# A change to a kernel

A Trainium2 kernel in raw Bass. Each change is traced through the code before it is run; then its result is given, and at the end why.

## The inputs

From the reference program:

~~~python
D_MODEL = 1024
BATCH = 1
SEQ = 256
DEPTH = 1
MEM_LEN = 256
HEAD_DIM = 64
N_HEADS = D_MODEL // HEAD_DIM
N_KV_GROUPS = 4
HEADS_PER_GROUP = N_HEADS // N_KV_GROUPS
CMP_BLOCK = 32
CMP_STRIDE = 16
SEL_BLOCK = 64
SEL_TOP_N = 16
WINDOW = 512
Q_BLOCK = 128
SEL_Q_CHUNK = 16
CONV_CH = D_MODEL
CONV_WIDTH = 31
X_HEADS = 4
X_HEAD_DIM = D_MODEL // X_HEADS
D_FF = int(math.ceil(8 * D_MODEL / 3 / 256)) * 256
REL_BUCKETS = 32
REL_MAX_DIST = 128
EPS = 1e-6
SPLIT_SIZES = (
    2 * CONV_CH,
    N_HEADS * HEAD_DIM,
    N_KV_GROUPS * HEAD_DIM,
    N_KV_GROUPS * HEAD_DIM,
    N_KV_GROUPS * HEAD_DIM,
    N_KV_GROUPS * HEAD_DIM,
    N_KV_GROUPS * HEAD_DIM,
    N_KV_GROUPS * HEAD_DIM,
    3 * N_HEADS,
    D_MODEL,
    D_MODEL,
)
N_IN = sum(SPLIT_SIZES)
SPLIT_POINTS = tuple(int(v) for v in np.cumsum(SPLIT_SIZES)[:-1])
D_MIX = D_MODEL
D_A = D_MIX // 2
D_B = D_MIX - D_A
A_GROUPS = 8
A_GROUP_DIM = D_A // A_GROUPS
CHUNK = 128
B_HEADS = 8
N_KEYS = 128
def setup_inputs(seed=0):
    out = dict(first_inputs(seed))
    for name, value in second_inputs(seed + 1).items():
        if name != "x":
            out[name + "_2"] = value
    return out
def setup_inputs(seed=0):
    import zlib
    import numpy as np
    out = dict(_drawn_inputs(seed))
    spreads = {}
    factors = {'norm_mix_g': 3.104,
     'conv_ln_g': 2.726,
     'norm_x_g': 6.649,
     'ln_v_g_2': 10.55,
     'ln_v_b_2': 9.861,
     'b_spatial_2': 10.412,
     'out_norm_a_g_2': 10.774,
     'out_norm_b_g_2': 10.305,
     'norm2_g_2': 9.936,
     'final_norm_g_2': 8.178,
     'conv_dw_b': 3.234,
     'conv_ln_b': 4.726,
     'norm_ffn_g': 4.305}
    for name, (base, spread) in spreads.items():
        noise = np.random.default_rng([zlib.crc32(name.encode()), seed]).standard_normal(out[name].shape)
        drawn = base * np.exp(spread * noise) if base else spread * noise
        out[name] = __import__('jax').numpy.asarray(drawn.astype(out[name].dtype))
    for name, factor in factors.items():
        out[name] = (out[name] * factor).astype(out[name].dtype)
    return out
~~~

## The kernel

This version passes the check below. Parts that the changes do not touch are left out, as marked.

~~~python
from contextlib import ExitStack
import math
import numpy as np
import concourse.bass as bass
from concourse import mybir
F32 = mybir.dt.float32
F32R = mybir.dt.float32r
U32 = mybir.dt.uint32
ALU = mybir.AluOpType
ACT = mybir.ActivationFunctionType
AX = mybir.AxisListType.X
# ... lines 12 to 17 stand in the diff
EPS = 1e-6
NEG = -1e30
MAX_FLOOR = -1e29
G, R, HD = 4, 4, 64
NH = G * R
CONV_W = 31
CMP_BLOCK, CMP_STRIDE = 32, 16
NCMP = (S - CMP_BLOCK) // CMP_STRIDE + 1
XH, XHD = 4, 256
FC = 22
H2, HD2 = 8, 64
PH, TOPK, NK = 8, 16, 128
NEXP = 128
# ... lines 31 to 38 stand in the diff
for _name, _n in STAGES:
    FIRST[_name] = UNITS
    UNITS += _n
(G_MIX, G_X, G_FFN, G_FINAL, G_NORM1, G_NORM2, CONV_B, CONV_LNG, CONV_LNB, G_OUT2, G_BOTH) = range(11)
def build(nc, stream, xT_d, memT_d, cols_d, dw_d, onehot_d, relb_d, pos_d, w1_d, w2_d, ident_d, iota_d,
          lnv_d, rope_d, wsT_d, bs_d, lc_d, skT_d, fg_d, out_d):
    ctx = ExitStack()
    with ctx:
        def sb(name, shape, dt=F32):
            return ctx.enter_context(nc.sbuf_tensor(name, shape, dt))
        def sem(name):
            return ctx.enter_context(nc.semaphore(name))
        raw = sb("ring_raw", [P, RING, D])
        w_hi = sb("ring_hi", [P, RING, D], F32R)
        w_lo = sb("ring_lo", [P, RING, D], F32R)
        a_hi = sb("operand_hi", [P, KC, S], F32R)
        a_lo = sb("operand_lo", [P, KC, S], F32R)
        h_hi = sb("hidden_hi", [P, 2, S], F32R)
        h_lo = sb("hidden_lo", [P, 2, S], F32R)
        arena = sb("arena", [P, P * S])
        ident = sb("ident", [P, P])
        ones = sb("ones_mean", [P, P])
        cols = sb("gain_columns", [P, 11, KC])
# ... lines 62 to 69 left out
        def at(offset, *dims):
            n = int(np.prod(dims))
            v = arena[:, offset:offset + n]
            if len(dims) == 2:
                v = v.rearrange("p (a b) -> p a b", a=dims[0])
            elif len(dims) == 3:
                v = v.rearrange("p (a b c) -> p a b c", a=dims[0], b=dims[1])
            elif len(dims) == 4:
                v = v.rearrange("p (a b c d) -> p a b c d", a=dims[0], b=dims[1], c=dims[2])
            return v
        xT = at(0, KC, S)
        hf = at(2048, KC, S)
        sq = at(4096, KC, S)
        cacc = at(6144, KC, S)
        qT = at(8192, KC, S)
        kcT, vcT, ksT, kwT = (at(10240 + 512 * n, 2, S) for n in range(4))
        vrows = at(12288, TT, 512)
# ... lines 87 to 102 stand in the diff
        mean2 = at(32546, KC, 2)
        gate = at(6144, 2, S)
        onehot = at(6144, 512)
        relb = at(6656, NH)
        brow = at(6688, 512)
        pT = at(4096, 2, 2, 384)
        pcT = at(5632, 2, S)
        xprob = at(29936, 2, 512)
        xpT = at(4096, 2, 512)
        ua, va = at(6144, TT, 512), at(7168, TT, 512)
# ... lines 113 to 143 left out
        wall = at(0, P, S)
        tile_hot = act2[:].rearrange("p q (t i) -> p q t i", t=TB)
        fin = at(0, TT, D)
# ... lines 147 to 153 stand in the diff
        unit_done = sem("unit_done")
        bank_free = [sem(f"bank_free{b}") for b in range(8)]
        act_seq, dve_seq, pool_seq = sem("act_seq"), sem("dve_seq"), sem("pool_seq")
        consts_in, const2_in, lnv_in = sem("consts_in"), sem("const2_in"), sem("lnv_in")
        x_in, mem_in = sem("x_in"), sem("mem_in")
        onehot_in = sem("onehot_in")
        w1_in = sem("w1_in")
        init = sem("init")
        norm_sq = sem("norm_sq")
# ... lines 163 to 168 left out
        opnd_hi = sem("opnd_hi")
        opnd_ready = sem("opnd_ready")
        brow_done = sem("brow_done")
# ... lines 172 to 178 stand in the diff
        scores = sem("scores")
        biased = sem("biased")
        exped = sem("exped")
        scale_ready = sem("scale_ready")
        scaled = sem("scaled")
        probsT = sem("probsT")
        attended = sem("attended")
# ... lines 186 to 190 left out
        y_ready = sem("y_ready")
# ... lines 192 to 221 left out
        ehid_ready = sem("ehid_ready")
        fin_copy = sem("fin_copy")
        fin_out = sem("fin_out")
# ... lines 225 to 232 stand in the diff
        SQUARED = [1 + KC * (k - 1) for k in range(6)]
        uses, filled, base = [0] * 8, {}, {}
        def emptied(eng, name):
            b, n = filled[name]
            eng.wait_ge(bank_free[b], n)
        block = ctx.enter_context(nc.Block())
        @block.sync
        def _(sp):
            def load(u, slot, guarded):
                if guarded:
                    sp.wait_ge(lo_ready, u - RING + 1)
                src = stream[u] if isinstance(u, int) else stream[bass.ds(u, 1)].rearrange("a p n -> p (a n)")
                sp.dma_start(raw[:, slot, :], src).then_inc(landed[slot], 16)
# ... lines 246 to 258 left out
        def _(pe):
            def take(b, name=None):
                if uses[b]:
                    pe.wait_ge(bank_free[b], uses[b])
                uses[b] += 1
                if name is not None:
                    filled[name] = (b, uses[b])
            def drained(*banks):
                for b in banks:
                    pe.wait_ge(bank_free[b], uses[b])
            def unit(u):
                pe.wait_ge(lo_ready, u + 1)
# ... lines 271 to 276 left out
            def project_cols(u, b, name=None, first=None):
                s = u % RING
                unit(u)
                take(b, name)
                for c in range(KC):
                    c0 = slice(c * P, (c + 1) * P)
                    if first is not None:
                        chunk_ready(first, c)
                    m = three(bank[b][:, 0:S], w_hi[:, s, c0], w_lo[:, s, c0], a_hi[:, c, :], a_lo[:, c, :],
                              c == 0, c == KC - 1)
                m.then_inc(unit_done, 1)
            def project_rows(u0, b, name, first=None):
                for t in range(TT):
                    take(b + t, (name, t))
                for j in range(4):
                    s = (u0 + j) % RING
                    unit(u0 + j)
                    for k in range(2):
                        c = 2 * j + k
                        if first is not None:
                            chunk_ready(first, c)
                        n0 = slice(k * 512, (k + 1) * 512)
                        for t in range(TT):
                            t0 = slice(t * P, (t + 1) * P)
                            o = bank[b + t][:, :]
                            pe.matmul(o, a_hi[:, c, t0], w_hi[:, s, n0], start=c == 0, stop=False)
                            pe.matmul(o, a_hi[:, c, t0], w_lo[:, s, n0], start=False, stop=False)
                            m = pe.matmul(o, a_lo[:, c, t0], w_hi[:, s, n0], start=False, stop=c == KC - 1)
                    m.then_inc(unit_done, 1)
            def operand(k):
                if k in FROM_PSUM:
                    drained(4, 5, 6, 7)
                else:
                    pe.wait_ge(opnd_ready, READY[k])
            def norm(k, b=3):
                take(b, ("norm", k))
                for c in range(KC):
                    pe.wait_ge(norm_sq, SQUARED[k] + c + 1 if k else 1)
                    m = pe.matmul(bank[b][:, 0:S], ones[:], sq[:, c, :], start=c == 0, stop=c == KC - 1)
                m.then_inc(norm_sum, 1)
            def norm_cols(k, b):
                take(b, ("cols", k))
                for c in range(KC):
                    pe.wait_ge(norm_sq, SQUARED[k] + c + 1)
                    for t in range(TT):
# ... lines 322 to 378 stand in the diff
                return c, slice(s * HD, (s + 1) * HD), 2 * (c // 4) + s, c // 4
            def nsa_scores(hh):
                c, r, g, gp = head(hh)
                for b, kT in enumerate((ksT, kwT)):
# ... lines 383 to 391 left out
            def nsa_transposes(hh):
# ... lines 393 to 398 left out
                for t in range(TT):
                    m = pe.transpose(bank[6 + s][0:NCMP, t * P:(t + 1) * P], prob[:, s, 768 + t * NCMP:768 + (t + 1) * NCMP], ident[:])
                m.then_inc(probsT, 1)
            def nsa_values(hh):
# ... lines 403 to 410 stand in the diff
                    v0 = slice(b * 256 + g * HD, b * 256 + (g + 1) * HD)
                    pe.matmul(o[r, 0:S], vrows[:, 0, v0], pT[:, s, b, 0:S], start=b == 0, stop=False, skip_group_check=True)
                    pe.matmul(o[r, P:S], vrows[:, 1, v0], pT[:, s, b, S:S + P], start=False, stop=False, skip_group_check=True)
# ... lines 414 to 427 stand in the diff
                m = pe.matmul(bank[0][:, 0:S], ones[:], cacc[:, c, :], start=c == 0, stop=c == KC - 1)
            m.then_inc(conv_sum, 1)
            pe.wait_ge(conv_cent, 1)
            take(1, "cvar")
# ... lines 432 to 450 left out
            drained(4, 5, 6, 7)
# ... lines 452 to 650 left out
            def expert_down(u, slot, n, par, last=False):
                pe.wait_ge(lo_ready, u + 1)
                pe.wait_ge(ehid_ready, n + 1)
                for t in range(TT):
                    t0 = slice(t * P, (t + 1) * P)
                    for half in range(2):
                        n0 = slice(half * 512, (half + 1) * 512)
# ... lines 658 to 661 left out
                m.then_inc(unit_done, 1)
# ... lines 663 to 672 left out
                    expert_down(i * RING + (u0 + k), (u0 + k) % RING, i * RING + k, k % 2)
            for n in range(NEXP - RING, NEXP):
# ... lines 675 to 707 stand in the diff
                pool.wait_ge(exped, hh + 1)
                for b in range(3):
                    for t in range(TT):
                        n0, n1 = [(0, P), (P, 384)][t] if b < 2 else (t * NCMP, (t + 1) * NCMP)
                        v = prob[:, s, 384 * b + n0:384 * b + n1]
                        ins = pool.tensor_scalar(v, v, rinv[:, s, 2 * b + t:2 * b + t + 1], 1.0, ALU.mult, ALU.mult)
                ins.then_inc(scaled, 1)
            for h in range(XH):
                pool.wait_ge(xs_rinv, h + 1)
                emptied(pool, ("xs", h))
                for t in range(TT):
                    v = xprob[:, h % 2, t * S:(t + 1) * S]
                    ins = pool.tensor_scalar(v, v, rinv[:, h % 2, t:t + 1], 1.0, ALU.mult, ALU.mult)
                ins.then_inc(xs_scaled, 1)
            pool.wait_ge(norm_sum, 3)
            for dst, src in ((wsT, wsT_d), (rope, rope_d), (bs, bs_d), (lc, lc_d), (skT, skT_d), (iota, iota_d)):
                pool.dma_start(dst, src).then_inc(const2_in, 16)
            for n in range(2):
                pool.dma_start(lnv[:, n, :], lnv_d[n:n + 1, :].to_broadcast([P, 512])).then_inc(lnv_in, 16)
# ... lines 727 to 738 left out
            pool.dma_start(fg, fg_d.to_broadcast([P, D])).then_inc(fg_in, 16)
        @block.scalar
        def _(act):
# ... lines 742 to 747 left out
            def hi_to(n):
                for u in range(rounded[0], min(n, UNITS)):
                    hi(u, u % RING)
                rounded[0] = max(rounded[0], n)
            def after(ins):
                ins.then_inc(act_seq, 1)
                seq[0] += 1
                act.wait_ge(act_seq, seq[0])
            def from_unit(u):
                hi_to(u + RING)
                act.wait_ge(unit_done, u + 1)
            def copy_cols(name, n, dst, scale=1.0, func=ACT.Copy):
                from_unit(U[name] + n)
                b, _ = filled[(name, n)]
                act.activation(dst, bank[b][:, 0:S], func, scale=scale).then_inc(bank_free[b], 1)
            def copy_rows(name, first, dst, scale=1.0, func=ACT.Copy):
                from_unit(first + 3)
                for t in range(TT):
                    b, _ = filled[(name, t)]
                    act.activation(dst[t], bank[b][:, :], func, scale=scale).then_inc(bank_free[b], 1)
            def norm(k, b=3):
                act.wait_ge(norm_sum, k + 1)
                act.activation(std[:], bank[b][:, 0:S], ACT.Sqrt, bias=eps[:, 0:1]).then_inc(bank_free[b], 1)
            def squares(c):
                act.activation(sq[:, c, :], xT[:, c, :], ACT.Square).then_inc(norm_sq, 1)
# ... lines 773 to 779 left out
            def operand(k, source, ready, first=0, scale=None):
                hi_to(FIRST_USE[k] + RING - 1)
                act.wait_ge(unit_done, FIRST_USE[k]) if FIRST_USE[k] else None
                for c in range(KC):
                    ready(c)
                    act.activation(a_hi[:, c, :], source(c), ACT.Copy, scale=1.0 if scale is None else scale(c))\
                       .then_inc(opnd_hi, 1)
            def normed_operand(k, n):
                operand(k, lambda c: hf[:, c, :], lambda c: act.wait_ge(norm_out, KC * n + c + 1))
# ... lines 789 to 801 stand in the diff
                    emptied(act, ("uconv", 2 * (j - 2)))
                b, _ = filled[("uconv", 2 * j + 1)]
# ... lines 804 to 834 stand in the diff
                for b in range(3):
                    for t in range(TT):
                        n0, n1 = [(0, P), (P, 384)][t] if b < 2 else (t * NCMP, (t + 1) * NCMP)
                        v = prob[:, s, 384 * b + n0:384 * b + n1]
# ... lines 839 to 853 stand in the diff
                act.wait_ge(conv_ln, c + 1)
                act.activation(sq[:, c, :], hf[:, c, :], ACT.Silu, bias=cols[:, CONV_LNB, c:c + 1]).then_inc(conv_act, 1)
            operand(O_CONV, lambda c: sq[:, c, :], lambda c: act.wait_ge(conv_act, c + 1))
            hi_to(U["wout"] + RING - 1)
            operand(O_Y, lambda c: hf[:, c, :], lambda c: act.wait_ge(y_ready, c + 1))
# ... lines 859 to 861 left out
            def x_exp(h):
# ... lines 863 to 866 left out
                for t in range(TT):
                    ins = act.activation(xprob[:, s, t * S:(t + 1) * S], bank[s][:, t * S:(t + 1) * S], ACT.Exp,
                                         bias=mx[:, s, t:t + 1], accum_out=sums[:, s, t:t + 1])
                ins.then_inc(bank_free[s], 1)
            hi_to(U["xo"] + RING - 1)
            x_exp(0)
            for h in range(XH):
# ... lines 874 to 879 left out
                act.activation(xpT[:, s, :], bank[2 + s][:, :], ACT.Copy).then_inc(bank_free[2 + s], 1)
                for k in range(2):
# ... lines 882 to 884 left out
                    act.activation(a_hi[:, c, :], bank[b][:, 0:S], ACT.Copy).then_inc(opnd_hi, 1)
# ... lines 886 to 1047 left out
        def _(dve):
# ... lines 1049 to 1053 left out
            def lo_to(n):
                for u in range(split_done[0], min(n, UNITS)):
                    lo(u, u % RING)
                split_done[0] = max(split_done[0], n)
            def after(ins):
                ins.then_inc(dve_seq, 1)
                seq[0] += 1
                dve.wait_ge(dve_seq, seq[0])
            def from_unit(u):
                lo_to(u + RING)
                dve.wait_ge(unit_done, u + 1)
# ... lines 1065 to 1067 left out
            def normed(n, gain, dst):
                rstd(("norm", n))
                for c in range(KC):
                    dve.scalar_tensor_tensor(dst[:, c, :], xT[:, c, :], cols[:, gain, c:c + 1], std[:], ALU.mult, ALU.mult)\
                       .then_inc(norm_out, 1)
            def scaled_rest(k, gain):
                lo_to(FIRST_USE[k] + RING - 1)
                for c in range(KC):
                    dve.wait_ge(opnd_hi, KC * k + c + 1)
                    dve.scalar_tensor_tensor(a_lo[:, c, :], xT[:, c, :], cols[:, gain, c:c + 1], a_hi[:, c, :].bitcast(F32),
                                             ALU.mult, ALU.subtract).then_inc(opnd_ready, 1)
            def operand_rest(k, source):
                lo_to(FIRST_USE[k] + RING - 1)
                h0 = KC * k
                for c in range(KC):
                    dve.wait_ge(opnd_hi, h0 + c + 1)
                    dve.tensor_tensor(a_lo[:, c, :], source(c), a_hi[:, c, :].bitcast(F32), ALU.subtract)\
                       .then_inc(opnd_ready, 1)
            def residual(name):
                for j in range(KC):
                    from_unit(U[name] + j)
                    b, _ = filled[(name, j)]
# ... lines 1090 to 1145 stand in the diff
                if hh >= 2:
                    dve.wait_ge(probsT, hh - 1)
                for b in range(2):
                    for t in range(TT):
                        n0, n1 = ((0, P), (P, 384))[t]
                        ins = dve.tensor_tensor_reduce(prob[:, s, 384 * b + n0:384 * b + n1], bank[b][:, n0:n1],
                                                       bias[:, hh, P:S] if t == 0 else bias[:, hh, 0:S], 1.0, MAX_FLOOR,
                                                       ALU.add, ALU.max, mx[:, s, 2 * b + t:2 * b + t + 1])
                    ins.then_inc(bank_free[b], 1)
                for t in range(TT):
                    j0 = CMP_BLOCK - 1 + P * (1 - t)
                    ins = dve.tensor_tensor_reduce(prob[:, s, 768 + t * NCMP:768 + (t + 1) * NCMP],
# ... lines 1158 to 1163 left out
                dve.tensor_scalar(mx[:, s, :], mx[:, s, :], -1.0, None, ALU.mult).then_inc(biased, 1)
            def nsa_scale(hh):
                s = hh % 2
                dve.wait_ge(exped, hh + 1)
                after(dve.tensor_scalar(rinv[:, s, :], sums[:, s, :], 1e-30, None, ALU.max))
# ... lines 1169 to 1195 stand in the diff
               .then_inc(bank_free[0], 1)
            emptied(dve, "cmean")
            dve.tensor_tensor(hf, cacc, cacc, ALU.mult).then_inc(conv_cent, 1)
            dve.wait_ge(conv_var, 1)
            rstd("cvar")
# ... lines 1201 to 1206 stand in the diff
                b, _ = filled[("pw", j)]
                dve.tensor_tensor(cacc[:, j, :], bank[b][:, 0:S], gcon[:, j, :], ALU.mult).then_inc(bank_free[b], 1)
# ... lines 1209 to 1217 stand in the diff
            rstd(("norm", N_X))
            for j in range(8):
                from_unit(U["xq"] + j)
                b, _ = filled[("xq", j)]
                dve.scalar_tensor_tensor(qT[:, j, :], bank[b][:, 0:S], XHD ** -0.5, std[:], ALU.mult, ALU.mult)\
                   .then_inc(bank_free[b], 1)
            def x_max(h):
# ... lines 1225 to 1227 left out
                dve.tensor_scalar(mx[:, s, 0:TT], mx[:, s, 0:TT], -1.0, None, ALU.mult).then_inc(xs_max, 1)
            lo_to(U["xo"] + RING - 1)
            x_max(0)
            for h in range(XH):
# ... lines 1232 to 1238 left out
                for k in range(2):
                    c = 2 * h + k
                    dve.wait_ge(opnd_hi, KC * O_XO + c + 1)
# ... lines 1242 to 1248 left out
            def ffn_pre(u, par):
                dve.wait_ge(unit_done, u + 1)
# ... lines 1251 to 1531 left out
            for t in range(TT):
                dve.scalar_tensor_tensor(fin[:, t, :], fin[:, t, :], sums[:, 0, t:t + 1], fg, ALU.mult, ALU.mult).then_inc(fin_out, 1)
def c_units(w):
    k, n = w.shape
    return w.reshape(KC, P, n // P, P).transpose(2, 1, 0, 3).reshape(n // P, P, D)
def r_units(w):
    return w.reshape(4, 2, P, 512).transpose(0, 2, 1, 3).reshape(4, P, D)
# ... lines 1539 to 1545 left out
def kernel(**inputs):
# ... lines 1547 to 1550 left out
    feats = np.concatenate([np.arange(h * HD, (h + 1) * HD) for h in heads])
    w = a["w_in"][0]
    cut = np.cumsum([2 * D, NH * HD] + [G * HD] * 6 + [3 * NH, D, D])
    wu, wq, wkc, wvc, wks, wvs, wkw, wvw, wg, wgc, wga = np.split(w, cut[:-1], axis=1)
    glu = np.stack([wu[:, :D].reshape(D, KC, P), wu[:, D:].reshape(D, KC, P)], axis=2).reshape(D, 2 * D)
    wg = wg.reshape(D, 3, NH)[:, [1, 2, 0]][:, :, heads].reshape(D, 3 * NH)
    gates = np.concatenate([wg, np.zeros((D, P - 3 * NH), np.float32)], axis=1)
    xkv, fin, fout = a["xkv_w"][0], a["ffn_in_w"][0], a["ffn_out_w"][0]
    F = FC * P
    fa, fb, fd = c_units(fin[:, :F]), c_units(fin[:, F:]), fout.reshape(FC, P, D)
    ffn = [fa[0], fb[0]]
    for f in range(1, FC):
        ffn += [fa[f], fb[f], fd[f - 1]]
    ffn.append(fd[FC - 1])
    w2i = a["w_in_2"][0]
# ... lines 1566 to 1574 stand in the diff
    cols = np.stack([chunks(v)[:, :, 0] for v in (
        a["norm_mix_g"][0], a["norm_x_g"][0], a["norm_ffn_g"][0], a["final_norm_g"], a["norm1_g_2"][0], a["norm2_g_2"][0],
        a["conv_dw_b"][0], a["conv_ln_g"][0], a["conv_ln_b"][0],
        np.concatenate([a["out_norm_a_g_2"][0], a["out_norm_b_g_2"][0]]))], axis=1)
# ... lines 1579 to 1583 left out
    lc = np.where(seen > 0, np.log(np.maximum(seen, 1)), NEG).astype(np.float32).reshape(TT, P, S).transpose(1, 0, 2)
    inv = (1.0 / (np.float32(10000.0) ** (np.arange(0, HD2, 2, dtype=np.float32) / np.float32(HD2)))).astype(np.float32)
    ang = np.arange(S, dtype=np.float32)[:, None] * inv[None, :]
    rope = np.stack([np.cos(ang), np.sin(ang)], axis=1).astype(np.float32).reshape(TT, P, 2, 32).transpose(1, 0, 2, 3)
# ... lines 1588 to 1594 stand in the diff
        "skT": a["sub_keys_2"][0].transpose(2, 0, 1), "fg": a["final_norm_g_2"][None, :],
    }
# ... lines 1597 to 1605 left out
~~~

## The check

Each version is built for the chip and then run in the instruction-level simulator with its race detector on. The run must end, and the outputs must be finite and agree with the reference within bounds. A version can fail by a data race, a semaphore race, a deadlock, NaN or inf, wrong values, a read of memory that it has not written, or a refusal by the build. The simulator fills memory that was never written with NaN and refuses most reads of bytes that still belong to an earlier tile.

## Change 1, to the kernel above

~~~diff
--- before.py
+++ after.py
@@ -12,6 +12,7 @@
 P = 128
 S = 256
 TT = S // P
+SHIFTS = 16
 D = 1024
 KC = D // P
 RING = 4
@@ -31,8 +32,8 @@
 EARLY = NEXP // 2
 TB = 4
 BLOCKS = S // TB
-STAGES = [("uconv", 16), ("q", 8), ("kc", 2), ("vc", 2), ("ks", 2), ("kw", 2), ("v", 4), ("gates", 1),
-          ("gconv", 8), ("gattn", 8), ("xk", 8), ("xv", 8), ("pw", 8), ("wout", 8), ("xq", 8), ("xo", 8),
+STAGES = [("xk", 8), ("xv", 8), ("kc", 2), ("vc", 2), ("uconv", 16), ("q", 8), ("ks", 2), ("kw", 2), ("gates", 1), ("v", 4),
+          ("gattn", 8), ("gconv", 8), ("pw", 8), ("wout", 8), ("xq", 8), ("xo", 8),
           ("ffn", 3 * FC), ("ua", 4), ("va", 4), ("q2", 4), ("k2", 4), ("v2", 4), ("wout2", 8),
           ("wq2", 2 * PH), ("expert_u", NEXP), ("expert_v", NEXP)]
 FIRST, UNITS = {}, 0
@@ -87,16 +88,16 @@
         gcon = at(13312, KC, S)
         gatt = at(15360, KC, S)
         bias = at(17408, NH, 384)
-        w1 = [at(17408, CMP_BLOCK, P), at(23552, CMP_BLOCK, P)]
-        z = [at(21504, CMP_BLOCK, 2, NCMP), at(22464, CMP_BLOCK, 2, NCMP)]
+        w1 = at(13312, 2, CMP_BLOCK // 2, HD)
+        z = [at(15360, G + 1, S), at(29936, G + 1, S)]
         kx = at(23552, KC, S)
         vx = at(25600, TT, D)
         vconv = at(27648, KC, CONV_W - 1 + S)
         prob = at(29936, 2, 800)
         dw = at(31536, KC, CONV_W)
         w2 = at(31784, 2, P)
-        pos = at(32040, 2, CMP_BLOCK)
-        cmid = at(32104, 2, 2 * NCMP)
+        cmid = at(32040, 2, G * NCMP)
+        posterm = at(32160, 2)
         kcmp = at(32164, 2 * NCMP)
         gates = at(32194, 3, NH, TT)
         vcmp = at(32290, 2, P)
@@ -147,7 +148,7 @@
         fsq = at(2048, TT, D)
         fg = at(4096, D)
         bank = [ctx.enter_context(nc.psum_tensor(f"bank{b}", [P, 512], F32)) for b in range(8)]
-        bias_d = nc.dram_tensor("bias_rows", [NH, P, 512], F32, kind="Internal")
+        bias_d = nc.dram_tensor("bias_rows", [NH, SHIFTS, 512], F32, kind="Internal")
         landed = [sem(f"unit_landed{s}") for s in range(RING)]
         hi_ready = sem("hi_ready")
         lo_ready = sem("lo_ready")
@@ -172,7 +173,8 @@
         brow_sb = sem("brow_sb")
         brow_out = sem("brow_out")
         bias_in = sem("bias_in")
-        z_ready = sem("z_ready")
+        z_in = [sem("kc_shifted"), sem("vc_shifted")]
+        gate_sig = sem("gate_sig")
         cmp_h = sem("cmp_h")
         cmp_o = sem("cmp_o")
         taps = sem("taps")
@@ -225,8 +227,8 @@
         fg_in = sem("fg_in")
         stored = sem("stored")
         U = FIRST
-        (O_MIX, O_MEM, O_CONV, O_Y, O_X, O_XO, O_FFN, O_2, O_MIX2, O_PEER, O_EXP) = range(11)
-        FIRST_USE = [U[n] for n in ("uconv", "xk", "pw", "wout", "xq", "xo", "ffn", "ua", "wout2", "wq2", "expert_u")]
+        (O_MEM, O_MIX, O_CONV, O_Y, O_X, O_XO, O_FFN, O_2, O_MIX2, O_PEER, O_EXP) = range(11)
+        FIRST_USE = [U[n] for n in ("xk", "kc", "pw", "wout", "xq", "xo", "ffn", "ua", "wout2", "wq2", "expert_u")]
         FROM_PSUM = (O_XO, O_MIX2)
         READY = [KC * (k + 1 - sum(f < k for f in FROM_PSUM)) for k in range(11)]
         (N_MIX, N_X, N_FFN, N_2, N_PEER) = range(5)
@@ -322,57 +324,39 @@
                         m = pe.matmul(bank[b][:, 2 * t:2 * t + 2], sq[:, c, t * P:(t + 1) * P], mean2[:, c, :],
                                       start=c == 0 and t == 0, stop=c == KC - 1, skip_group_check=True)
                 m.then_inc(col_sum, 1)
+            cj = 0
+            for n in range(8):
+                project_cols(U["xk"] + n, 4 + cj % 4, ("xk", n), O_MEM if n == 0 else None)
+                cj += 1
             pe.wait_ge(onehot_in, 32)
             take(2, "brow")
             pe.matmul(bank[2][0:NH, :], relb[0:32], onehot[0:32], start=True, stop=True).then_inc(brow_done, 1)
             pe.wait_ge(init, 2)
             norm(N_MIX)
-            operand(O_MIX)
-            cj = 0
-            for name in ("uconv", "q", "kc", "vc", "ks", "kw"):
+            project_rows(U["xv"], 0, "xv0")
+            project_rows(U["xv"] + 4, 2, "xv1")
+            for name in ("kc", "vc", "uconv", "q", "ks", "kw"):
                 for n in range(dict(STAGES)[name]):
-                    project_cols(U[name] + n, 4 + cj % 4, (name, n))
+                    project_cols(U[name] + n, 4 + cj % 4, (name, n), O_MIX if (name, n) == ("kc", 0) else None)
                     cj += 1
-            project_rows(U["v"], 0, "v")
-            u = U["gates"]
-            unit(u)
-            for t in range(TT):
-                t0 = slice(t * P, (t + 1) * P)
-                take(2 + t, ("gates", t))
-                for c in range(KC):
-                    n0 = slice(c * P, c * P + 3 * NH)
-                    o, s = bank[2 + t][:, 0:3 * NH], u % RING
-                    pe.matmul(o, a_hi[:, c, t0], w_hi[:, s, n0], start=c == 0, stop=False)
-                    pe.matmul(o, a_hi[:, c, t0], w_lo[:, s, n0], start=False, stop=False)
-                    m = pe.matmul(o, a_lo[:, c, t0], w_hi[:, s, n0], start=False, stop=c == KC - 1)
-            m.then_inc(unit_done, 1)
-            for name in ("gconv", "gattn"):
-                for n in range(8):
-                    project_cols(U[name] + n, 4 + cj % 4, (name, n))
-                    cj += 1
-            pe.wait_ge(w1_in, 16 * 12)
+            pe.wait_ge(w1_in, 16 * 9)
             for kv in range(2):
-                pe.wait_ge(z_ready, kv + 1)
+                pe.wait_ge(z_in[kv], 64)
                 take(kv)
-                for l in range(CMP_BLOCK):
-                    m = pe.matmul(bank[kv][:, 0:2 * NCMP], w1[kv][:, l, :], z[kv][:, l, :, :].rearrange("p a b -> p (a b)"),
-                                  start=l == 0, stop=l == CMP_BLOCK - 1)
+                for l in range(CMP_BLOCK // 2):
+                    m = pe.matmul(bank[kv][0:HD, 0:(G + 1) * NCMP], w1[:, kv, l, :],
+                                  z[kv][:, :, 2 * l:2 * l + CMP_STRIDE * (NCMP - 1) + 1:CMP_STRIDE],
+                                  start=l == 0, stop=l == CMP_BLOCK // 2 - 1)
                 m.then_inc(cmp_h, 1)
             drained(0)
             take(2, "kcmp")
-            pe.matmul(bank[2][:, 0:2 * NCMP], w2[:, 0, :], cmid[:, 0, :], start=True, stop=True).then_inc(cmp_o, 1)
+            pe.matmul(bank[2][:, 0:G * NCMP], w2[0:HD, 0, :], cmid[0:HD, 0, :], start=True, stop=True).then_inc(cmp_o, 1)
             drained(1)
             take(3, "vcmp")
-            for g2 in range(2):
-                m = pe.matmul(bank[3][0:NCMP, g2 * P:(g2 + 1) * P], cmid[:, 1, g2 * NCMP:(g2 + 1) * NCMP], w2[:, 1, :],
+            for g in range(G):
+                m = pe.matmul(bank[3][0:NCMP, g * HD:(g + 1) * HD], cmid[0:HD, 1, g * NCMP:(g + 1) * NCMP], w2[0:HD, 1, 0:HD],
                               start=True, stop=True)
             m.then_inc(cmp_o, 1)
-            operand(O_MEM)
-            for n in range(8):
-                project_cols(U["xk"] + n, 4 + cj % 4, ("xk", n))
-                cj += 1
-            project_rows(U["xv"], 0, "xv0")
-            project_rows(U["xv"] + 4, 2, "xv1")
             drained(*range(8))
             def head(hh):
                 c, s = hh // 2, hh % 2
@@ -403,8 +387,8 @@
                 c, r, g, gp = head(hh)
                 s = hh % 2
                 if s == 0:
-                    take(4 + c % 2, ("o", c))
-                o = bank[4 + c % 2]
+                    take(4, ("o", c))
+                o = bank[4]
                 for name in (("pT", 0, hh), ("pT", 1, hh), ("sc", hh)):
                     emptied(pe, name)
                 for b in range(2):
@@ -414,14 +398,29 @@
                 pe.matmul(o[r, 0:S], vcmp[0:NCMP, gp, r], pcT[0:NCMP, s, :], start=False, stop=True,
                           skip_group_check=True).then_inc(attended, 1)
             nsa_scores(0)
+            u = U["gates"]
+            unit(u)
+            for t in range(TT):
+                t0 = slice(t * P, (t + 1) * P)
+                take(4 + t, ("gates", t))
+                for c in range(KC):
+                    n0 = slice(c * P, c * P + 3 * NH)
+                    o, s = bank[4 + t][:, 0:3 * NH], u % RING
+                    pe.matmul(o, a_hi[:, c, t0], w_hi[:, s, n0], start=c == 0, stop=False)
+                    pe.matmul(o, a_hi[:, c, t0], w_lo[:, s, n0], start=False, stop=False)
+                    m = pe.matmul(o, a_lo[:, c, t0], w_hi[:, s, n0], start=False, stop=c == KC - 1)
+            m.then_inc(unit_done, 1)
             nsa_scores(1)
+            project_rows(U["v"], 2, "v")
             nsa_transposes(0)
+            drained(4, 5)
             for hh in range(NH):
                 if hh + 2 < NH:
                     nsa_scores(hh + 2)
                 if hh + 1 < NH:
                     nsa_transposes(hh + 1)
                 nsa_values(hh)
+                project_cols(U["gattn"] + hh, 5, ("gate", hh))
             pe.wait_ge(taps, KC * CONV_W)
             take(0, "cmean")
             for c in range(KC):
@@ -675,33 +674,40 @@
                 expert_down(u0 + n, (u0 + n) % RING, n, n % 2, last=n == NEXP - 1)
         @block.gpsimd
         def _(pool):
+            pool.dma_start(hf, memT_d).then_inc(mem_in, 16)
             pool.dma_start(xT, xT_d).then_inc(x_in, 16)
-            pool.dma_start(ident[:], ident_d).then_inc(consts_in, 16)
-            pool.dma_start(cols[:, 0:10, :], cols_d).then_inc(consts_in, 16)
             pool.dma_start(onehot[0:32], onehot_d).then_inc(onehot_in, 16)
             pool.dma_start(relb[0:32], relb_d).then_inc(onehot_in, 16)
+            pool.dma_start(cols[:, 0:10, :], cols_d).then_inc(consts_in, 16)
+            pool.dma_start(ident[:], ident_d).then_inc(consts_in, 16)
             pool.dma_start(dw, dw_d).then_inc(consts_in, 16)
             pool.memset(ones[:], 1.0 / D).then_inc(init, 1)
             pool.memset(eps[:], EPS).then_inc(init, 1)
             pool.memset(vconv[:, :, 0:CONV_W - 1], 0.0).then_inc(init, 1)
-            for w in (w1[0], w1[1], w2):
-                pool.memset(w, 0.0).then_inc(pool_seq, 1)
-            pool.wait_ge(pool_seq, 3)
             for kv in range(2):
-                for half in range(2):
-                    r = slice(half * HD, (half + 1) * HD)
-                    pool.dma_start(w1[kv][r, :, r], w1_d[kv]).then_inc(w1_in, 16)
-                    pool.dma_start(w2[r, kv, r], w2_d[kv]).then_inc(w1_in, 16)
-                    pool.dma_start(pos[r, kv, :], pos_d[kv]).then_inc(w1_in, 16)
+                pool.memset(z[kv][:, G, :], 0.0).then_inc(pool_seq, 1)
             emptied(pool, "brow")
             pool.wait_ge(brow_sb, 1)
-            pool.dma_start(bias_d.ap(), brow[0:NH].unsqueeze(1).to_broadcast([NH, P, 512])).then_inc(brow_out, 16)
+            pool.dma_start(bias_d.ap(), brow[0:NH].unsqueeze(1).to_broadcast([NH, SHIFTS, 512])).then_inc(brow_out, 16)
+            pool.wait_ge(pool_seq, 2)
+            pool.dma_start(w2[0:HD, 0, 0:HD], w2_d[0]).then_inc(w1_in, 16)
+            pool.dma_start(w2[0:HD, 0, HD:P], w2_d[0]).then_inc(w1_in, 16)
+            pool.dma_start(w2[0:HD, 1, 0:HD], w2_d[1]).then_inc(w1_in, 16)
+            for kv in range(2):
+                pool.dma_start(z[kv][0:HD, G, 0:CMP_BLOCK], pos_d[kv]).then_inc(w1_in, 16)
+                pool.dma_start(z[kv][HD:P, G, 0:CMP_BLOCK - 1], pos_d[kv][:, 1:CMP_BLOCK]).then_inc(w1_in, 16)
+                pool.dma_start(w1[:, kv, :, :].rearrange("p a b -> p (a b)"), w1_d[kv]).then_inc(w1_in, 16)
+            for kv, (name, src) in enumerate((("kc", kcT), ("vc", vcT))):
+                for j in range(2):
+                    emptied(pool, (name, j))
+                for odd in range(2):
+                    r = slice(odd * HD, (odd + 1) * HD)
+                    pool.dma_start(z[kv][0:HD, odd:G:2, :], src[r, :, :]).then_inc(z_in[kv], 16)
+                    pool.dma_start(z[kv][HD:P, odd:G:2, 0:S - 1], src[r, :, 1:S]).then_inc(z_in[kv], 16)
             pool.wait_ge(brow_out, 16)
-            pool.wait_ge(opnd_ready, READY[O_MIX])
-            pool.dma_start(hf, memT_d).then_inc(mem_in, 16)
-            pool.wait_ge(cmp_o, 2)
-            for h in range(NH):
-                pool.dma_start(bias[:, h, :], bass.AP(bias_d, h * P * 512 + P - 1, [[511, P], [1, 384]])).then_inc(bias_in, 16)
+            for p0 in range(0, P, SHIFTS):
+                rows = bass.AP(bias_d, P - 1 - p0, [[511, SHIFTS], [SHIFTS * 512, NH], [1, 384]])
+                pool.dma_start(bias[p0:p0 + SHIFTS, :, :], rows).then_inc(bias_in, 16)
             for hh in range(NH):
                 s = hh % 2
                 pool.wait_ge(scale_ready, hh + 1)
@@ -789,13 +795,22 @@
             def row_std(v, n):
                 act.wait_ge(stat_ready, n)
                 act.activation(v, v, ACT.Sqrt, bias=eps[:, 0:1]).then_inc(stat_std, 1)
-            hi_to(RING)
+            operand(O_MEM, lambda c: hf[:, c, :], lambda c: act.wait_ge(mem_in, 16))
+            act.wait_ge(x_in, 16)
+            act.activation(sq, xT, ACT.Square).then_inc(norm_sq, 1)
+            for j in range(8):
+                copy_cols("xk", j, kx[:, j, :])
             act.wait_ge(brow_done, 1)
             act.activation(brow[0:NH, 0:S], bank[2][0:NH, 0:S], ACT.Copy).then_inc(bank_free[2], 1)
             act.wait_ge(init, 2)
             norm(N_MIX)
+            for half in range(2):
+                copy_rows(f"xv{half}", U["xv"] + 4 * half, [vx[:, t, half * 512:(half + 1) * 512] for t in range(TT)])
             act.wait_ge(consts_in, 48)
             normed_operand(O_MIX, 0)
+            for name, dst in (("kc", kcT), ("vc", vcT)):
+                for j in range(2):
+                    copy_cols(name, j, dst[:, j, :])
             for j in range(KC):
                 from_unit(U["uconv"] + 2 * j + 1)
                 if j >= 2:
@@ -804,31 +819,23 @@
                 act.activation(act2[:, j % 2, :], bank[b][:, 0:S], ACT.Sigmoid).then_inc(bank_free[b], 1)
             for j in range(8):
                 copy_cols("q", j, qT[:, j, :], scale=HD ** -0.5)
-            for name, dst in (("kc", kcT), ("vc", vcT), ("ks", ksT), ("kw", kwT)):
+            for name, dst in (("ks", ksT), ("kw", kwT)):
                 for j in range(2):
                     copy_cols(name, j, dst[:, j, :])
-            copy_rows("v", U["v"], [vrows[:, t, :] for t in range(TT)])
-            from_unit(U["gates"])
-            for t in range(TT):
-                b, _ = filled[("gates", t)]
-                act.activation(gates[:, :, :, t], bank[b][:, 0:3 * NH].rearrange("p (b h) -> p b h", b=3), ACT.Sigmoid)\
-                   .then_inc(bank_free[b], 1)
-            for name, dst in (("gconv", gcon), ("gattn", gatt)):
-                for j in range(8):
-                    copy_cols(name, j, dst[:, j, :], func=ACT.Sigmoid)
             for kv in range(2):
                 act.wait_ge(cmp_h, kv + 1)
-                act.activation(cmid[:, kv, :], bank[kv][:, 0:2 * NCMP], ACT.Silu).then_inc(bank_free[kv], 1)
+                after(act.activation(posterm[0:HD, kv:kv + 1], bank[kv][0:HD, G * NCMP:G * NCMP + 1], ACT.Copy))
+                act.activation(cmid[0:HD, kv, :], bank[kv][0:HD, 0:G * NCMP], ACT.Silu, bias=posterm[0:HD, kv:kv + 1])\
+                   .then_inc(bank_free[kv], 1)
             act.wait_ge(cmp_o, 1)
-            act.activation(kcmp, bank[2][:, 0:2 * NCMP], ACT.Copy).then_inc(bank_free[2], 1)
+            for odd in range(2):
+                r = slice(odd * HD, (odd + 1) * HD)
+                k4 = bank[2][r, 0:G * NCMP].rearrange("p (a o n) -> p a o n", a=2, o=2)[:, :, odd, :]
+                ins = act.activation(kcmp[r, :].rearrange("p (a n) -> p a n", a=2), k4, ACT.Copy)
+            ins.then_inc(bank_free[2], 1)
             act.wait_ge(cmp_o, 2)
             act.activation(vcmp[0:NCMP], bank[3][0:NCMP, 0:2 * P].rearrange("p (a b) -> p a b", a=2), ACT.Copy)\
                .then_inc(bank_free[3], 1)
-            operand(O_MEM, lambda c: hf[:, c, :], lambda c: act.wait_ge(mem_in, 16))
-            for j in range(8):
-                copy_cols("xk", j, kx[:, j, :])
-            for half in range(2):
-                copy_rows(f"xv{half}", U["xv"] + 4 * half, [vx[:, t, half * 512:(half + 1) * 512] for t in range(TT)])
             def nsa_exp(hh):
                 s = hh % 2
                 act.wait_ge(biased, hh + 1)
@@ -839,15 +846,36 @@
                         k = 2 * b + t
                         ins = act.activation(v, v, ACT.Exp, bias=mx[:, s, k:k + 1], accum_out=sums[:, s, k:k + 1])
                 ins.then_inc(exped, 1)
+            from_unit(U["gates"])
+            for t in range(TT):
+                b, _ = filled[("gates", t)]
+                act.activation(gates[:, :, :, t], bank[b][:, 0:3 * NH].rearrange("p (b h) -> p b h", b=3), ACT.Sigmoid)\
+                   .then_inc(bank_free[b], 1)
             nsa_exp(0)
+            hi_to(U["v"] + RING)
             nsa_exp(1)
+            copy_rows("v", U["v"], [vrows[:, t, :] for t in range(TT)])
+            def gate_copy(n):
+                act.wait_ge(unit_done, U["gattn"] + n + 1)
+                dst = gatt[:, n, :] if n < KC else gcon[:, n - KC, :]
+                act.activation(dst, bank[5][:, 0:S], ACT.Copy).then_inc(bank_free[5], 1)
             for hh in range(NH):
+                s = hh % 2
                 act.wait_ge(probsT, hh + 1)
                 if hh >= 2:
                     act.wait_ge(attended, hh - 1)
-                act.activation(pT[:, hh % 2, 0, :], bank[2][:, 0:384], ACT.Copy).then_inc(bank_free[2], 1)
+                act.activation(pT[:, s, 0, :], bank[2][:, 0:384], ACT.Copy).then_inc(bank_free[2], 1)
+                act.activation(pT[:, s, 1, :], bank[3][:, 0:384], ACT.Copy).then_inc(bank_free[3], 1)
+                act.activation(pcT[0:NCMP, s, :], bank[6 + s][0:NCMP, 0:S], ACT.Copy).then_inc(bank_free[6 + s], 1)
+                if hh:
+                    gate_copy(hh - 1)
+                hi_to(U["gattn"] + hh + RING)
                 if hh + 2 < NH:
                     nsa_exp(hh + 2)
+            gate_copy(NH - 1)
+            emptied(act, ("gate", NH - 1))
+            for v in (gatt, gcon):
+                act.activation(v, v, ACT.Sigmoid).then_inc(gate_sig, 1)
             act.wait_ge(conv_var, 1)
             act.activation(std[:], bank[1][:, 0:S], ACT.Sqrt, bias=eps[:, 0:1]).then_inc(bank_free[1], 1)
             for c in range(KC):
@@ -1090,56 +1118,47 @@
                     dve.tensor_tensor(xT[:, j, :], bank[b][:, 0:S], xT[:, j, :], ALU.add).then_inc(bank_free[b], 1)
                 for j in range(KC):
                     emptied(dve, (name, j))
-            dve.wait_ge(x_in, 16)
-            dve.tensor_tensor(sq, xT, xT, ALU.mult).then_inc(norm_sq, 1)
-            lo_to(RING - 1)
+            operand_rest(O_MEM, lambda c: hf[:, c, :])
             dve.wait_ge(onehot_in, 32)
             dve.memset(brow[0:NH, S:2 * S], NEG).then_inc(brow_sb, 1)
             dve.wait_ge(consts_in, 48)
-            normed(N_MIX, G_MIX, hf)
-            operand_rest(O_MIX, lambda c: hf[:, c, :])
             dve.tensor_tensor(cols[:, G_BOTH, :], cols[:, G_FINAL, :], cols[:, G_NORM1, :], ALU.mult)
             dve.memset(mean2[:, :, 0], 1.0 / D)
             dve.scalar_tensor_tensor(mean2[:, :, 1], cols[:, G_FINAL, :], 1.0 / D, cols[:, G_FINAL, :], ALU.mult, ALU.mult)
+            lo_to(U["xv"] + RING)
+            normed(N_MIX, G_MIX, hf)
+            operand_rest(O_MIX, lambda c: hf[:, c, :])
             dve.wait_ge(init, 3)
-            for j in range(KC):
-                from_unit(U["uconv"] + 2 * j + 1)
+            dve.wait_ge(brow_out, 16)
+            def glu(j):
+                dve.wait_ge(unit_done, U["uconv"] + 2 * j + 2)
                 emptied(dve, ("uconv", 2 * j + 1))
                 b, _ = filled[("uconv", 2 * j)]
                 dve.tensor_tensor(vconv[:, j, CONV_W - 1:], bank[b][:, 0:S], act2[:, j % 2, :], ALU.mult)\
                    .then_inc(bank_free[b], 1)
-            for j in range(KC):
                 emptied(dve, ("uconv", 2 * j))
-            dve.wait_ge(brow_out, 16)
             def tap(n):
-                k, c = n // KC, n % KC
+                pair, k, c = n // (2 * CONV_W), n // 2 % CONV_W, n % 2
+                c += 2 * pair
                 v, w = vconv[:, c, k:k + S], dw[:, c, k:k + 1]
                 if k == 0:
                     ins = dve.tensor_scalar(cacc[:, c, :], v, w, cols[:, CONV_B, c:c + 1], ALU.mult, ALU.add)
                 else:
-                    dve.wait_ge(taps, n - KC + 1)
+                    dve.wait_ge(taps, n - 1)
                     ins = dve.scalar_tensor_tensor(cacc[:, c, :], v, w, cacc[:, c, :], ALU.mult, ALU.add)
                 ins.then_inc(taps, 1)
-            first, last = U["q"], U["pw"]
-            for u in range(first, last):
-                if u == U["v"]:
-                    for kv, (name, off) in enumerate((("kc", 10240), ("vc", 10752))):
-                        for j in range(2):
-                            emptied(dve, (name, j))
-                        if kv == 0:
-                            dve.wait_ge(w1_in, 16 * 12)
-                        blocks = bass.AP(arena, off, [[P * S, P], [1, CMP_BLOCK], [S, 2], [CMP_STRIDE, NCMP]])
-                        dve.tensor_tensor(z[kv], blocks, pos[:, kv, :].unsqueeze(2).unsqueeze(3)
-                                          .to_broadcast([P, CMP_BLOCK, 2, NCMP]), ALU.add).then_inc(z_ready, 1)
-                if u == U["xk"]:
-                    operand_rest(O_MEM, lambda c: hf[:, c, :])
+            tapped = [0]
+            def some_taps(count):
+                for n in range(tapped[0], min(tapped[0] + count, KC * CONV_W)):
+                    tap(n)
+                tapped[0] = min(tapped[0] + count, KC * CONV_W)
+            for u in range(U["kc"], U["gates"]):
                 lo_to(u + RING)
-                for n in range(KC * CONV_W * (u - first) // (last - first), KC * CONV_W * (u + 1 - first) // (last - first)):
-                    tap(n)
-            for t in range(TT):
-                emptied(dve, ("gates", t))
-            emptied(dve, ("gattn", 7))
-            dve.wait_ge(bias_in, 16 * NH)
+                j = u - U["uconv"] - 2
+                if 0 <= j < 2 * KC and j % 2 == 0:
+                    glu(j // 2)
+                if u >= U["uconv"] + 4:
+                    some_taps(3)
             def nsa_bias(hh):
                 s = hh % 2
                 dve.wait_ge(scores, hh + 1)
@@ -1169,27 +1188,37 @@
                 after(dve.reciprocal(rinv[:, s, :], rinv[:, s, :]))
                 r3 = rinv[:, s, :].rearrange("p (b t) -> p b t", b=3)
                 dve.tensor_tensor(r3, r3, gates[:, :, hh, :], ALU.mult).then_inc(scale_ready, 1)
-            def nsa_gated(c):
+            def nsa_out(c):
                 dve.wait_ge(attended, 2 * c + 2)
                 b, _ = filled[("o", c)]
-                dve.tensor_tensor(gatt[:, c, :], bank[b][:, 0:S], gatt[:, c, :], ALU.mult).then_inc(bank_free[b], 1)
+                dve.tensor_copy(qT[:, c, :], bank[b][:, 0:S]).then_inc(bank_free[b], 1)
+            lo_to(U["gates"] + RING)
+            dve.wait_ge(bias_in, 16 * (P // SHIFTS))
             nsa_bias(0)
+            some_taps(2)
+            lo_to(U["v"] + RING)
+            nsa_bias(1)
+            for t in range(TT):
+                emptied(dve, ("gates", t))
             nsa_scale(0)
-            nsa_bias(1)
+            some_taps(2)
+            lo_to(U["v"] + 1 + RING)
+            nsa_scale(1)
+            for j in range(2, 4):
+                some_taps(3)
+                lo_to(U["v"] + j + RING)
             for hh in range(NH):
-                s = hh % 2
-                if hh + 1 < NH:
-                    nsa_scale(hh + 1)
-                dve.wait_ge(probsT, hh + 1)
-                if hh >= 2:
-                    dve.wait_ge(attended, hh - 1)
-                dve.tensor_copy(pcT[0:NCMP, s, :], bank[6 + s][0:NCMP, 0:S]).then_inc(bank_free[6 + s], 1)
-                dve.tensor_copy(pT[:, s, 1, :], bank[3][:, 0:384]).then_inc(bank_free[3], 1)
                 if hh + 2 < NH:
                     nsa_bias(hh + 2)
-                if s == 0 and hh:
-                    nsa_gated(hh // 2 - 1)
-            nsa_gated(KC - 1)
+                if hh and hh % 2 == 0:
+                    nsa_out(hh // 2 - 1)
+                lo_to(U["gattn"] + hh + RING)
+                some_taps(2)
+                if hh + 2 < NH:
+                    nsa_scale(hh + 2)
+                some_taps(4)
+            some_taps(KC * CONV_W)
+            nsa_out(KC - 1)
             dve.wait_ge(conv_sum, 1)
             dve.wait_ge(taps, KC * CONV_W)
             dve.tensor_tensor(cacc, cacc, bank[0][:, 0:S].unsqueeze(1).to_broadcast([P, KC, S]), ALU.subtract)\
@@ -1201,6 +1230,8 @@
             for c in range(KC):
                 dve.scalar_tensor_tensor(hf[:, c, :], cacc[:, c, :], cols[:, CONV_LNG, c:c + 1], std[:], ALU.mult, ALU.mult)\
                    .then_inc(conv_ln, 1)
+            dve.wait_ge(gate_sig, 2)
+            dve.tensor_tensor(qT, qT, gatt, ALU.mult)
             operand_rest(O_CONV, lambda c: sq[:, c, :])
             for j in range(KC):
                 from_unit(U["pw"] + j) if j < KC - 1 else (lo_to(U["wout"] + RING - 1), dve.wait_ge(unit_done, U["wout"]))
@@ -1209,9 +1240,7 @@
                 emptied(dve, ("pw", j))
                 if j == 0:
                     dve.wait_ge(conv_act, KC)
-                    emptied(dve, ("o", KC - 1))
-                    emptied(dve, ("o", KC - 2))
-                dve.tensor_tensor(hf[:, j, :], cacc[:, j, :], gatt[:, j, :], ALU.add).then_inc(y_ready, 1)
+                dve.tensor_tensor(hf[:, j, :], cacc[:, j, :], qT[:, j, :], ALU.add).then_inc(y_ready, 1)
             operand_rest(O_Y, lambda c: hf[:, c, :])
             residual("wout")
             scaled_rest(O_X, G_X)
@@ -1566,9 +1595,9 @@
     eu = a["expert_u_2"][0].reshape(NEXP, P, KC, P).transpose(0, 3, 2, 1).reshape(NEXP, P, D)
     ev = a["expert_v_2"][0].reshape(NEXP, P, D)
     stream = np.concatenate([
-        c_units(glu), c_units(wq[:, feats]), c_units(wkc), c_units(wvc), c_units(wks), c_units(wkw),
-        r_units(np.concatenate([wvs, wvw], axis=1)), c_units(gates), c_units(wgc[:, feats]), c_units(wga[:, feats]),
-        c_units(xkv[:, :D]), r_units(xkv[:, D:D + 512]), r_units(xkv[:, D + 512:]),
+        c_units(xkv[:, :D]), r_units(xkv[:, D:D + 512]), r_units(xkv[:, D + 512:]), c_units(wkc), c_units(wvc),
+        c_units(glu), c_units(wq[:, feats]), c_units(wks), c_units(wkw), c_units(gates),
+        r_units(np.concatenate([wvs, wvw], axis=1)), c_units(wga[:, feats]), c_units(wgc[:, feats]),
         c_units(a["conv_pw_w"][0][:, feats]), c_units(a["w_out"][0][feats]), c_units(a["xq_w"][0]), c_units(a["xo_w"][0]),
         np.stack(ffn)] + [r_units(w2i[:, 512 * n:512 * (n + 1)]) for n in range(5)] + [
         c_units(a["w_out_2"][0]), c_units(a["w_query_2"][0]), eu, ev])
@@ -1588,7 +1617,7 @@
     host = {
         "stream": stream, "xT": chunks(a["x"][0].T), "memT": chunks(a["mem"][0].T), "cols": cols,
         "dw": chunks(a["conv_dw_w"][0].T), "onehot": onehot, "relb": a["rel_bias"][:, heads],
-        "pos": a["cmp_pos"][0].transpose(0, 2, 1), "w1": a["cmp_w1"][0].transpose(0, 2, 1, 3), "w2": a["cmp_w2"][0],
+        "pos": a["cmp_pos"][0].transpose(0, 2, 1), "w1": a["cmp_w1"][0].reshape(2, CMP_BLOCK // 2, P, HD).transpose(0, 2, 1, 3).reshape(2, P, -1), "w2": a["cmp_w2"][0],
         "ident": np.eye(P, dtype=np.float32), "iota": np.tile(np.arange(P, dtype=np.float32), (P, 1)),
         "lnv": np.stack([a["ln_v_g_2"][0], a["ln_v_b_2"][0]]), "rope": rope,
         "wsT": a["w_spatial_2"][0].transpose(2, 0, 1), "bs": a["b_spatial_2"][0].T, "lc": lc,
~~~

### Trace

1. Hunks in diff order.
- New `SHIFTS`; `STAGES` reordered to xk, xv, kc, vc, uconv, q, ks, kw, gates, v, gattn, gconv.
- `w1`, `z`, `cmid`, `posterm` are placed anew and `pos` goes; `bias_d` shrinks to 16 rows per head.
- `z_in`, `gate_sig` replace `z_ready`; O_MEM becomes operand 0.
- PE: memory projections first, packed compression matmuls, gates and v inside attention, "o" on bank 4, 16 gate units on bank 5.
- Pool: z built by DMA, 8 bias DMAs.
- ACT: squares, pT/pcT copies, late sigmoids.
- DVE: `glu`, paired taps, `nsa_out` into qT.
- Host: stream, w1 layout.

2. Units. The starts are xk 0, xv 8, kc 16, vc 18, uconv 20, q 36, ks 44, kw 46, gates 48, v 49, gattn 53, gconv 61, pw 69. The host stream has the same order, with wga before wgc. `gate_copy` sends n<8 to gatt, the rest to gcon. These agree.

3. Arena. NCMP=15. `w1` is 13312..15360 (gcon). `z[0]` is 15360..16640 (gatt), `z[1]` 29936..31216 (prob). `cmid` ends at 32160, `posterm` at 32162, `kcmp` starts at 32164. `bias` is 17408..23552, kx starts at 23552. PE finishes the z and w1 reads before `drained(*range(8))`, and the first prob write follows `scores`, the first gate copy follows unit 53. No live overlap.

4. Are all z bytes read also written? The slice starts at 2l and steps 16: l=0 reads 0..224, l=15 reads 30..254. The upper half is filled by `0:S - 1`, columns 0..254; column 255 is never read. Row G is memset over 256 columns, then pos covers 0..31 below and 0..30 above, after `pool.wait_ge(pool_seq, 2)`. Only column G*15 is used, where n=0. `w1_in` gets 3+2*3=9 increments of 16, matching 16*9; each `z_in` gets 4*16=64. Pool waits for `emptied(pool, (name, j))` before reading kcT.

5. Values of the compression. Host w1 as (l pair, 128, 64) puts parity and feature on partitions, matching the shifted halves. Adding the pos term as a bias gives W(x+pos); `after` orders posterm before its read as bias. w2 is duplicated over 128 columns, so both partition halves hold each key and `k4` picks group 2a+odd. vcmp columns g*64 match `[gp, r]`. The matmuls have a 2-D output of 75 and a 5 by 15 moving pattern: same count, steps on the free dimension only, partitions from dim 0. Whether the builder wants equal ranks is not printed.

6. Bias. Row p=p0+i reads offset 127-p0+511i+j, which is row i, column 127-p+j; for p=127, j=383 this is 383, for p=0 it is 510. Same as the old mapping. Eight DMAs give 128, and DVE waits `16 * (P // SHIFTS)`=128. The source is complete by `brow_out`.

7. Start, possible deadlock? ACT `operand(O_MEM)` rounds units 0..2, DVE splits them. ACT copies of xk round to unit 10. PE then does brow and norm before xv. DVE `lo_to(12)` needs unit 11 rounded: ACT has passed `norm` and enters xv0 with `hi_to(15)`, where 11 comes first. Unit 11 is split before DVE's `normed`. For xv1, DVE's `lo_to(19)` runs inside `operand_rest` and ACT's `from_unit(15)` reaches 18. The hf overwrite by `normed` follows DVE's waits on `opnd_hi` 8. ACT overwrites a_hi after unit_done 16. READY is 8, then 16. Closed.

8. Glu and taps. u=22 gives glu(0), waiting unit_done 22; PE unit 24 on bank 4 needs it and DVE's `lo_to(26)` needs only unit 21 finished. u=36 gives glu(7). Taps: n=0 is k0 c0, n=1 c1, n=2 k1 c0 waiting taps 1, that is tap 0 done; n=62 starts c=2, at u=44, after glu(3). cacc covers brow, and `brow_out` is waited first. Total taps: 72+10 before the loop, 96 in it, 70 after, 248 in all.

9. Attention start. DVE `lo_to(52)` is met by ACT's `from_unit(48)`, which rounds 51. DVE runs nsa_bias(0), then `lo_to(53)`; ACT rounds 52 after nsa_exp(0), which needs only biased 1. nsa_bias(1) follows; ACT exp(1) then `from_unit(52)` rounds to 55 as v units end. No cycle.

10. Attention loop. hh=0: ACT copies pT and pcT, rounds 56, then exp(2); PE scores(2) gets bank 6 from that pcT copy. DVE bias(2), `lo_to(57)`, scale(2) in the same order. hh=1: `gate_copy(0)` waits unit_done 54, issued by PE in its trip 0, needing only trip-0 pT copies. hh=2: values(2) takes bank 4, freed by nsa_out(0), which waits attended 2. hh=15: `hi_to(72)` needs unit_done 68, already waited in gate_copy(14). Closed. pT reuse is guarded by attended hh-1, rinv by the `probsT` wait in nsa_bias.

11. Does `nsa_out` overwrite live q? Chunk c serves heads 2c and 2c+1, and attended 2c+2 follows their scores. The old `emptied(dve, ("o", KC - 1))` is gone: nsa_out(7) writes qT, then `qT * gatt` reads it. The Trainium skill warns that a direct read-after-write on this engine is unsafe and that a semaphore or one intervening op removes it. Here `emptied(dve, "cmean")` waits for a later Vector instruction, and several more lie between; the queue is FIFO. The same holds between the product and `hf` through `emptied(dve, ("pw", j))`.

12. Gates. `emptied(act, ("gate", NH - 1))` covers all copies before the in-place sigmoids; DVE waits gate_sig 2 before gatt and gcon. a_hi stays O_MIX until unit_done 69, so gate units read valid operands. sq overwrites pT only after conv_var, behind values(15) on PE.

13. Nothing found breaks. The riskiest access is the product on qT, closed by the `cmean` wait on a later Vector instruction; second is the strided z read, closed by its last column 254. Residual doubt lies in the omitted lines and the rank of the moving pattern. The forecast is a pass.

Verdict before the run: it passes the check (chance of passing: 80 in 100).

### Result

The version passed the check. It also gave the right result on a Trainium2 chip.

## Why change 1 passed

A near version failed with a semaphore race:

~~~text
SemaphoreRace: PE (I-1295) waits for semaphore $139 z_in >= 64, which can be met by Pool (I-6233) (incremented it to 16), Pool (I-6234) (incremented it to 32), Pool (I-6235) (incremented it to 48), Pool (I-6236) (incremented it to 64) and also by Pool (I-6239) (incremented it to 80), Pool (I-6240) (incremented it to 96), Pool (I-6241) (incremented it to 112), Pool (I-6242) (incremented it to 128): on hardware the wait may pass after either.
~~~

From that version to this one:

~~~diff
--- before.py
+++ after.py
@@ -174,5 +174,5 @@
         brow_out = sem("brow_out")
         bias_in = sem("bias_in")
-        z_in = sem("z_in")
+        z_in = [sem("kc_shifted"), sem("vc_shifted")]
         gate_sig = sem("gate_sig")
         cmp_h = sem("cmp_h")
@@ -342,5 +342,5 @@
             pe.wait_ge(w1_in, 16 * 9)
             for kv in range(2):
-                pe.wait_ge(z_in, 64 * (kv + 1))
+                pe.wait_ge(z_in[kv], 64)
                 take(kv)
                 for l in range(CMP_BLOCK // 2):
@@ -703,6 +703,6 @@
                 for odd in range(2):
                     r = slice(odd * HD, (odd + 1) * HD)
-                    pool.dma_start(z[kv][0:HD, odd:G:2, :], src[r, :, :]).then_inc(z_in, 16)
-                    pool.dma_start(z[kv][HD:P, odd:G:2, 0:S - 1], src[r, :, 1:S]).then_inc(z_in, 16)
+                    pool.dma_start(z[kv][0:HD, odd:G:2, :], src[r, :, :]).then_inc(z_in[kv], 16)
+                    pool.dma_start(z[kv][HD:P, odd:G:2, 0:S - 1], src[r, :, 1:S]).then_inc(z_in[kv], 16)
             pool.wait_ge(brow_out, 16)
             for p0 in range(0, P, SHIFTS):
@@ -874,4 +874,5 @@
                     nsa_exp(hh + 2)
             gate_copy(NH - 1)
+            emptied(act, ("gate", NH - 1))
             for v in (gatt, gcon):
                 act.activation(v, v, ACT.Sigmoid).then_inc(gate_sig, 1)
~~~

The easiest place to break was the handover of the shifted copies from Pool's DMAs to PE. Pool issues four DMAs for kc, then four for vc. Between the groups it waits only on `emptied(pool, (name, j))`, which ACT's copies meet; nothing waits for the kc DMAs to land.

The near version had one `z_in` and `pe.wait_ge(z_in, 64 * (kv + 1))`. Its message says PE's wait for 64 can be met by I-6233 to I-6236 and also by I-6239 to I-6242; likely these are the kc and vc groups. The rule is in the message, and the DMA page of the Trainium skill gives the reason: with several DMAs in flight on one semaphore, a later one's engine completions can fill the count before an earlier one has landed. PE could then read `z[0]` too early.

Here `z_in = [sem("kc_shifted"), sem("vc_shifted")]`, each DMA increments `z_in[kv]`, and PE runs `pe.wait_ge(z_in[kv], 64)`. Each semaphore gets exactly 4 × 16 = 64, so only the full set for that kv meets the wait.

The same diff also adds `emptied(act, ("gate", NH - 1))`, which makes ACT wait for its own gate copies before the in-place Sigmoid. The near version's message does not mention that pair, so its effect alone was not run.

The trace in hindsight. The real risk closes on one count in step 4, "each `z_in` gets 4*16=64", which recounts as two copies for each of two values of `odd`. The trace checked the total but never asked whether vc's DMAs could meet kc's wait, so it left out why two semaphores are needed, and step 13 ranked the qT product as riskiest instead. Step 12 did name the `emptied` line that guards the gate copies.

The tap counts also hold: 72 + 10 + 96 + 70 = 248.

The result settles the doubt in steps 5 and 13 about the 5 by 15 moving pattern against a flat output of 75: the build accepts it. Step 10's claims about bank 6 and `rinv` lean partly on left-out lines of `nsa_scores` and `nsa_transposes`.

To carry over. When a change feeds two consumer waits from groups of DMAs that may be in flight together, check that each intermediate wait can be met only by its own group's increments, as well as that the totals match.
